# A change to a kernel

A Trainium2 kernel in raw Bass. Each change is traced through the code before it is run; then its result is given, and at the end why.

## The inputs

From the reference program:

~~~python
D_MODEL = 1024
BATCH = 1
SEQ = 256
DEPTH = 2
GRID_W = 64
CTX_LEN = 256
N_BRANCH = 3
BRANCH_W = 1024
Q_BLOCK = 128
EPS = 1e-6
ROPE_BASE = 10000.0
NEG_INF = -1e30
MLA_HEADS = 8
MLA_NOPE = 64
MLA_ROPE = 32
MLA_V = 128
MLA_Q_RANK = 384
MLA_KV_RANK = 256
DIFF_HEADS = 8
DIFF_HD = 64
DIFF_V = 2 * DIFF_HD
SWA_HEADS = 16
SWA_KV_HEADS = 4
SWA_GROUP = SWA_HEADS // SWA_KV_HEADS
SWA_HD = 64
WINDOW = 128
IN_SPLITS = (MLA_Q_RANK, MLA_KV_RANK, MLA_ROPE,
             DIFF_HEADS * 2 * DIFF_HD, DIFF_HEADS * 2 * DIFF_HD, DIFF_HEADS * DIFF_V,
             SWA_HEADS * SWA_HD, SWA_KV_HEADS * SWA_HD, SWA_KV_HEADS * SWA_HD,
             N_BRANCH * BRANCH_W, N_BRANCH * D_MODEL)
D_IN = sum(IN_SPLITS)
DEPTH_2 = 4
N_MIXERS = 3
CHUNK = 128
A_WIDTH = 2 * D_MODEL
A_GROUPS = 8
A_GROUP_DIM = A_WIDTH // A_GROUPS
HEAD_DIM = 128
B_HEADS = D_MODEL // HEAD_DIM
B_PATTERNS = ((128, 1), (512, 4), (2048, 16))
N_B_GROUPS = len(B_PATTERNS)
B_WIDTH = B_HEADS * HEAD_DIM
def setup_inputs(seed=0):
    out = dict(first_inputs(seed))
    for name, value in second_inputs(seed + 1).items():
        if name != "x":
            out[name + "_2"] = value
    return out
def setup_inputs(seed=0):
    import zlib
    import numpy as np
    out = dict(_drawn_inputs(seed))
    spreads = {}
    factors = {'b_mod': 3.304,
     'norm_g': 3.666,
     'mla_q_norm': 8.0,
     'mla_kv_norm': 8.0,
     'diff_subln': 6.383,
     'swa_sink': 8.0,
     'b_q_gain_2': 5.345,
     'b_k_gain_2': 6.35}
    for name, (base, spread) in spreads.items():
        noise = np.random.default_rng([zlib.crc32(name.encode()), seed]).standard_normal(out[name].shape)
        drawn = base * np.exp(spread * noise) if base else spread * noise
        out[name] = __import__('jax').numpy.asarray(drawn.astype(out[name].dtype))
    for name, factor in factors.items():
        out[name] = (out[name] * factor).astype(out[name].dtype)
    return out
~~~

## The kernel

This version passes the check below. Parts that the changes do not touch are left out, as marked.

~~~python
import math
from contextlib import ExitStack
import concourse.bass as bass
import numpy as np
from concourse import mybir
F32 = mybir.dt.float32
F32R = mybir.dt.float32r
ALU = mybir.AluOpType
ACT = mybir.ActivationFunctionType
AX_X = mybir.AxisListType.X
P = 128
D = 1024
KD = D // P
CTX_TILES = (0, 1)
LAT_TILES = (2, 3)
ALL_TILES = CTX_TILES + LAT_TILES
# ... lines 17 to 23 left out
OFF_SQ, OFF_SKV, OFF_Z, OFF_GM = 3744, 4768, 5280, 8352
# ... lines 25 to 32 left out
FIRST_LANDING = (7, 11, 8, 12, 5, 9, 6, 10, 0, 1, 2, 3, 4, 8, 12, 11, 0, 1, 2, 3, 4)
LAG = 3
PV_LAG = LAG + 2
PT_SLOTS = {0: 3, 1: 3, 2: 4}
NM_RING = 32
# ... lines 38 to 49 left out
    VEC[_name] = _at
    _at += _rows
# ... lines 52 to 57 stand in the diff
    def __init__(self, nc, ctx, known):
        self.nc, self.ctx, self.known = nc, ctx, known
        self.sems, self.count, self.seen = {}, {}, {}
    def sem(self, name):
        if name not in self.sems:
            self.sems[name] = self.ctx.enter_context(self.nc.semaphore(name))
        return self.sems[name]
    def up(self, name, key=None):
        self.count[name] = self.count.get(name, 0) + 1
        self.seen[name, key] = (name, self.count[name])
        return self.sem(name), 1
    def same(self, name, key, other):
        self.seen[name, key] = (other, self.count[other])
    def emptying(self, name, key, job):
        self.seen[name, key] = ("emptied", job)
    def at(self, name, key=None):
        if not self.known:
            return self.sem(name), 1
        other, value = self.known[name, key]
        if other == "emptied":
            return self.emptied(value)
        return self.sem(other), value
# ... lines 80 to 85 left out
    def filled(self, key):
        b, n = self.bank(key)
        return self.sem(f"bank{b}_filled"), n
    def emptied(self, key):
        b, n = self.bank(key)
        return self.sem(f"bank{b}_emptied"), n
    def empties(self, key):
        return self.sem(f"bank{self.bank(key)[0]}_emptied"), 1
class Unit:
    def __init__(self, kind, key, tiles, left, src, rows, col, width, **more):
        self.kind, self.key, self.tiles, self.left, self.width = kind, key, tiles, left, width
# ... lines 97 to 99 left out
        self.more = more
        self.at = []
        self.riders = []
        self.pfirst = self.plast = None
def plan():
# ... lines 105 to 107 left out
    def gemm(*args, **more):
        return place(Unit(*args, **more))
    riding = [(sums, m) for sums in (modulation_unit(*lj) for lj in SUMMED) for m in range(D // (P * KT))]
    def place(u):
        u.pfirst = len(to_split)
        for n, chunk in enumerate(u.chunks):
            u.at.append(len(chunks))
            if u.kind != "mod":
                to_split.append(len(chunks))
            chunks.append(chunk)
            if u.key in CARRIERS and n % 2:
                sums, m = riding.pop(0)
                sums.at.append(len(chunks))
                u.riders.append((n, sums, m))
                chunks.append(sums.chunks[m])
        u.plast = len(to_split) - 1
        steps.append(("gemm", u, None))
        if u.riders and u.riders[-1][2] == len(u.riders[-1][1].chunks) - 1:
            steps.append(("modulation",) + u.riders[-1][1].key[1:])
        if u.kind == "rope":
            steps.append(("rotate", u))
        return u
# ... lines 130 to 134 left out
    for l in (0, 1):
        qt = ALL_TILES if l == 0 else LAT_TILES
        w_in = ("w_in", l)
# ... lines 138 to 170 left out
            steps.append(("small",))
        gemm("z", ("z", l, 0, 0), qt, ("h", l), w_in, D, OFF_Z, 512, j=0, l=l, r=0, head=(l, 0, qt))
# ... lines 173 to 181 stand in the diff
                gemm("gm", ("gm", l, r, j), qt, ("h", l), w_in, D, OFF_GM + D * r + 512 * j, 512, j=j,
                     across=l == 0)
            if r == 2:
                steps.append(("gates", l, (0, 1) if l == 0 else (1,)))
            for j in range(2):
                if r == 2 and j == 1:
                    steps.append(("turn_acc", l, qt, 0))
                gemm("branch", ("t", l, r, j), qt, ("y", l, r), ("w_branch", l, r), D, 512 * j, 512, j=j, r=r, l=l,
                     across=l == 0)
# ... lines 191 to 225 left out
            gemm("update", ("o", l, j), qt, ("acc", l), ("w_out", l), D, 512 * j, 512, j=j, l=l, by_tile=renewing)
# ... lines 227 to 229 left out
        kind, j = i % 3, i // 3
# ... lines 231 to 313 left out
def program(nc, dram, out, known):
    ctx = ExitStack()
    with ctx:
        S = Signals(nc, ctx, known)
# ... lines 318 to 320 left out
        def place(name, shape, dt=F32, at=None):
            size = 4 * int(np.prod(shape[1:]))
            where = top[0] if at is None else at
            if at is None:
                top[0] += (size + 31) // 32 * 32
            return nc.alloc_sbuf_tensor_at(name, shape, dt, offset=where)
        X_AT = top[0]
        X = place("x", [P, 4, D])
        H_AT = top[0]
        HH = place("h_high", [P, KD, 512], F32R)
        HL = place("h_low", [P, KD, 512], F32R)
# ... lines 332 to 337 left out
        PTS_AT = top[0]
# ... lines 339 to 341 left out
        R = top[0]
        K16 = 16384
# ... lines 344 to 350 left out
        KL_X = place("k_low_by_x", [P, 8, 512], F32R, at=X_AT)
        Q_PARTS = place("q_parts", [P, 4, 4, 2, P], F32R, at=R + 4 * K16)
        KL_Q = place("k_low_by_q", [P, 16, 256], F32R, at=R)
        KL_Y = place("k_low_by_y", [P, 4, 512], F32R, at=R + 3 * K16)
        KL_ACC = place("k_low_by_acc", [P, 4, 512], F32R, at=R + 4 * K16)
        KL_K = place("k_low_by_k", [P, 4, 512], F32R, at=R + K16 + K16 // 2)
# ... lines 357 to 364 stand in the diff
        YL = place("y_low", [P, KD, 512], F32R, at=R + K16)
        MC = place("mla_c", [P, 4, QR + KVR + ROT], at=R + 3 * K16 + 20480)
        CH = place("c_high", [P, 5, 512], F32R, at=R + 3 * K16)
        CL = place("c_low", [P, 5, 512], F32R, at=R + 3 * K16 + 10240)
        XN = place("x_normed", [P, 4, D], at=R + 3 * K16)
        G = place("g", [P, 4, D], at=R + 2 * K16)
# ... lines 371 to 408 left out
        COND = place("cond", [P, KD, 2])
# ... lines 410 to 423 left out
        RL = place("row_inverse", [P, 2, 2, 16])
# ... lines 425 to 432 left out
        banks = [ctx.enter_context(nc.psum_tensor(f"bank{b}", [P, 512], F32)) for b in range(8)]
# ... lines 434 to 447 left out
        def ps(key):
            return banks[S.bank(key)[0]]
# ... lines 450 to 478 left out
        first = len(FIRST_LANDING)
# ... lines 480 to 519 left out
        def left_all(left, k):
            return (HH[:, k, :], HL[:, k, :]) if left[0] == "h" else (YH[:, k, :], YL[:, k, :])
# ... lines 522 to 528 left out
        def left_ready(left, k, t=None):
# ... lines 530 to 533 left out
            if left[0] == "h" and left[1] == 1:
                return S.at("spare_read", ("turn", "hs", (0 if t in CTX_TILES else 4) + k // 2))
            if left[0] == "h":
                return S.emptied(("turn", "h2", left[1] - 2, k // 2))
            if left[0] == "c":
# ... lines 539 to 544 stand in the diff
                return S.at("acc_split", k)
            if left[0] == "acc":
# ... lines 547 to 581 left out
        def q_scale(u):
            return {"dq": SCALE[1], "sq": SCALE[2]}.get(u.more["name"])
        def chunk_src(c):
            (src, k, kt, col, width) = chunks[c]
            w = dram[src[0]]
# ... lines 587 to 592 stand in the diff
        def _(sp):
            def rows(name, src, at, count, which):
# ... lines 595 to 622 left out
        def _(pool):
            by_key = {u.key: u for u in units}
            def load(dst, src, name):
                pool.dma_start(dst, src).then_inc(S.sem(name), 16)
# ... lines 627 to 662 left out
            def spread_keys(l):
                for b in range(2):
                    pool.wait_ge(*S.at("rope_parted", (("sk", l), b)))
                for part in (KH, KL_K):
                    for m in range(2):
                        own, other = slice(64 * m, 64 * m + 64), slice(64 - 64 * m, 128 - 64 * m)
                        pool.dma_start(part[other, 1:4:2, :],
                                       part[own, 0:4:2, :]).then_inc(S.sem(f"keys_spread{l}"), 16)
# ... lines 671 to 680 left out
            def part_queries(l, qt):
                todo = items(l, 0, qt)
                pool.wait_ge(*S.at("c_normed", (l, "q")))
                for i in range(0, len(todo), 2):
                    t, h = todo[i]
                    q = QT[0:MQ, h:h + 2, P * t:P * t + P]
                    high, low = q_pair(i)
# ... lines 688 to 690 left out
                    nc.gpsimd.tensor_copy(high, q).then_inc(*S.up("q_high", (l, i)))
                    pool.wait_ge(*S.at("q_high", (l, i)))
                    nc.gpsimd.tensor_tensor(low, q, high.bitcast(F32), ALU.subtract).then_inc(*S.up("q_parted", (l, i)))
            def sliding(l, qt):
                for t in qt:
                    for g in range(2):
                        hs = slice(8 * g, 8 * g + 8)
                        first = 8 * (2 * (t - qt[0]) + g) % NM_RING
# ... lines 699 to 701 left out
                        nc.gpsimd.tensor_tensor(ES[:, t % 2, hs], SINK[:, l, hs], NM[:, first:first + 8, 0],
                                                ALU.add).then_inc(*S.up("sink_moved", (l, t, g)))
            def load_window(l, qt):
                for t in qt:
# ... lines 706 to 711 stand in the diff
            rows("kv_norm", dram["mla_kv_norm"].rearrange("l (k p) -> (l k) p", p=P), VEC["kv_norm"], 4, 0)
            rows("subln", dram["diff_subln"], VEC["subln"], 2, 0)
# ... lines 714 to 742 left out
            for m in range(2):
                pool.wait_ge(*S.filled(("s", 0, 1, ALL_TILES[-1], DH - 1, m)))
            pool.wait_ge(S.sem("acc_saved"), 16)
            load(ACC_T[:, :, :].rearrange("p k n -> p (k n)"), acc_spill, "acc_back")
            load_window(0, ALL_TILES)
# ... lines 748 to 750 left out
                rotate(("sq", 0, j))
# ... lines 752 to 757 stand in the diff
            spread_rotated(1)
# ... lines 759 to 767 left out
                rotate(("sq", 1, j))
# ... lines 769 to 774 stand in the diff
                    load(BGROW[:, n, g, :], dram[name][0, g:g + 1, 0:ROT].to_broadcast([P, ROT]), "b_mask_landed")
            load(FNORM[:, :], dram["final_norm"].unsqueeze(0).to_broadcast([P, D]), "b_mask_landed")
            def load_spatial(j):
                load(WS[:, :, :], dram["a_w_s_2"][j].rearrange("g i j -> i g j"), "spatial_landed")
            def load_gain(j):
                load(GAIN[:, :], dram["a_v_gain_2"][j:j + 1, :].to_broadcast([P, 2048]), "gain_landed")
            pool.wait_ge(*S.filled(("turn", "acc", 1, KD - 1)))
# ... lines 782 to 795 left out
        def _(pe):
# ... lines 797 to 820 left out
            def gemm_by_tile(u):
                step = 0
                for t in u.tiles:
                    b = take("wide", (u.key, t))
                    for n, (src, k0, kt, col, width) in enumerate(u.chunks):
# ... lines 826 to 832 left out
                        for kk in range(kt):
                            k = k0 + kk
                            once(left_ready(u.left, k, t))
                            high, low = left_high_low(u.left, k, t)
# ... lines 837 to 847 left out
            def gemm_by_side(u):
                open_banks = {}
                step = 0
                for side in (CTX_TILES, LAT_TILES):
                    for n, (src, k0, kt, col, width) in enumerate(u.chunks):
# ... lines 853 to 859 left out
                        for t in side:
# ... lines 861 to 863 left out
                            for kk in range(kt):
                                k = k0 + kk
                                once(left_ready(u.left, k, t))
                                high, low = left_high_low(u.left, k, t)
# ... lines 868 to 878 left out
            def gemm(u, turned):
# ... lines 880 to 906 left out
                for n, (src, k0, kt, col, width) in enumerate(u.chunks):
# ... lines 908 to 914 left out
                    if u.more.get("tail") and n in (1, 2):
                        l, r, qt = u.more["tail"]
                        done = len(items(l, r, qt))
                        if n == 1:
                            attend(l, r, qt, done, done + LAG)
# ... lines 920 to 926 stand in the diff
                    for t in u.tiles:
                        if n == 0:
                            open_banks[t] = take(u.more.get("pool", "wide"), (u.key, t))
                        b = open_banks[t]
                        for kk in range(kt):
                            k = k0 + kk
                            once(left_ready(u.left, k, t))
# ... lines 934 to 941 stand in the diff
                                mm = pe.matmul(o, wl, high, start=False, stop=(k == u.kt - 1))
                                continue
                            wh, wl = WH[:, slot, kk, 0:width], WL[:, slot, kk, 0:width]
                            pe.matmul(o, high, wh, start=(k == 0), stop=False)
                            pe.matmul(o, high, wl, start=False, stop=False)
                            mm = pe.matmul(o, low, wh, start=False, stop=(k == u.kt - 1))
# ... lines 948 to 957 left out
            def gemm_turned(u):
# ... lines 959 to 961 left out
                for n, (src, k0, kt, col, width) in enumerate(u.chunks):
# ... lines 963 to 967 left out
                    for b in range(last + 1):
# ... lines 969 to 972 left out
                        for kk in range(kt):
# ... lines 974 to 976 left out
                            high, low = HH[:, k, a:512], HL[:, k, a:512]
# ... lines 978 to 987 left out
            def keys_and_values(u):
# ... lines 989 to 1003 left out
                for side, tiles in (("ctx", CTX_TILES), ("lat", LAT_TILES)):
                    b = take("wide", (u.key, side))
                    for t in tiles:
                        o = banks[b][:, 256 * (t % 2):256 * (t % 2) + 256]
                        for k in range(u.kt):
                            high, low = left_high_low(u.left, k, t)
# ... lines 1010 to 1036 left out
            def turn(key, parts, pool="turn", after=()):
                for event in after:
                    once(S.at(*event))
                b = take(pool, key)
                for src, col in parts:
                    p, m = src.shape
                    mm = pe.transpose(banks[b][0:m, col:col + p], src, IDENT[0:p, 0:p])
                mm.then_inc(*fills(b))
# ... lines 1045 to 1108 left out
                          [(("turn", "c", l, k), [(MC[:, t, P * k:P * k + P], P * t) for t in tiles], "turn4",
                            [("c_normed", (l, part))]) for k in C_PIECES[part]])
                if part == "kv":
                    rot = slice(QR + KVR - NOPE, QR + KVR + ROT)
                    turn_late(3, [(("turn", "rot", l), [(MC[:, t, rot], P * t) for t in tiles], "turn4",
                                   [("k_rot", l)])])
# ... lines 1115 to 1141 left out
            def attend(l, r, qt, start=FIRST, stop=None):
                todo = items(l, r, qt)
                width = VALUE[r]
                for i in range(start, stop or len(todo)):
                    if r == 0 and i % 2 == 0 and i < len(todo):
                        for n in (i, i + 1):
# ... lines 1148 to 1151 left out
                            high, low = (part[:, n % 2, :] for part in q_pair(n))
# ... lines 1153 to 1155 left out
                            pe.matmul(banks[b][:, 0:nk], high, kl, start=False, stop=True).then_inc(*fills(b))
# ... lines 1157 to 1180 left out
                    if r == 2 and i % 2 == 0 and PV_LAG < i < len(todo):
                        pair_values(l, todo, i - PV_LAG - 1)
                    if LAG <= i < len(todo) + LAG:
                        t, h = todo[i - LAG]
                        pe.wait_ge(*S.at("probs", (l, r, t, h)))
                        pr = probs_at(r, i - LAG)
# ... lines 1187 to 1194 stand in the diff
                        g, gn = h // GROUP[r], h % GROUP[r]
                        if gn == 0:
# ... lines 1197 to 1212 left out
            def pair_values(l, todo, n):
# ... lines 1214 to 1230 left out
                    for m in range(2):
                        S.same("pt_used", (l, 2, n + m), f"bank{b}_filled")
# ... lines 1233 to 1247 stand in the diff
            def turn_acc(l, qt, half):
                if l == 0:
# ... lines 1250 to 1387 left out
        def _(act):
            prepared = [0]
# ... lines 1390 to 1396 stand in the diff
                tables[0] += 1
# ... lines 1398 to 1401 left out
            def prepare(upto):
                while prepared[0] < min(upto, len(to_split)):
                    n = prepared[0]
                    c = to_split[n]
                    _, _, kt, _, width = chunks[c]
                    raw, landed = landing(c)
                    act.wait_ge(*landed)
                    act.wait_ge(*S.at("w_used", to_split[n - PART_SLOTS] if n >= PART_SLOTS else last_in_part[n]))
                    nc.scalar.activation(WH[:, n % PART_SLOTS, 0:kt, 0:width], raw[:, 0:kt, 0:width],
                                         ACT.Copy).then_inc(*S.up("w_high", c))
                    prepared[0] += 1
            def take_spare():
                n = spares[0]
                spares[0] += 1
                if n >= 2:
                    act.wait_ge(*S.nth("spare_read", n - 1))
                return spare(n)
            def gemm(u, turned):
                if turned and turns_inside(u):
                    prepare(u.plast + PART_SLOTS - 1)
                    turn_qk(turned)
                    turned = None
                if u.kind == "mod":
                    if u.key[2] == 3:
                        prepare(1)
                    take_modulation(u.key)
                    if u.key[2] == 3:
                        prepare(2)
                    return
# ... lines 1431 to 1436 stand in the diff
                for n, t in enumerate(u.tiles):
                    take_out(u, t)
                    if turned:
                        turn_piece(turned, n)
                if turned:
                    for n in range(len(u.tiles), len(turned.tiles)):
                        turn_piece(turned, n)
                if u.key in before_norm:
                    prepare(u.plast + PART_SLOTS + 1)
                if u.key[0] == "z" and u.key[2:] == (0, 0):
                    load_table(ACT.Exp)
# ... lines 1448 to 1475 left out
            def take_modulation(key):
# ... lines 1477 to 1480 left out
                nc.scalar.copy(MODROW[0:98, :], ps((key, 0))[0:98, 0:256]).then_inc(*S.empties((key, 0)))
# ... lines 1482 to 1488 left out
            def take_out(u, t):
                w = u.width
                for key in ((u.key, t),):
# ... lines 1492 to 1515 left out
                    if u.kind == "mla_c":
                        off = u.more["off"]
                        nc.scalar.copy(MC[:, t, off:off + w], src[:, 0:w]).then_inc(*S.empties(key))
                    elif u.kind == "mla_q":
                        st = stage(stage_no[key])
                        nc.scalar.copy(st[:, 0:w], src[:, 0:w]).then_inc(*S.empties(key))
                        if t in CTX_TILES:
                            S.emptying("staged", key, key)
                    elif u.kind == "mla_kv":
                        j = u.more["j"]
                        if t == "keys":
# ... lines 1527 to 1529 left out
                            last.then_inc(*S.up("turned_high", key))
                            continue
                        nc.scalar.copy(V[:, 0:2, 256 * j:256 * j + 256],
                                       src.rearrange("p (t f) -> p t f", t=2)).then_inc(*S.empties(key))
                    elif u.kind == "value":
                        j = u.more["j"]
                        nc.scalar.copy(V[:, t, 512 * j:512 * j + w], src[:, 0:w]).then_inc(*S.empties(key))
                    elif u.kind == "z" and u.key[2:] == (0, 0):
# ... lines 1538 to 1544 stand in the diff
                    elif u.kind == "a_v":
                        j = u.more["j"]
                        nc.scalar.activation(VV[:, t - 2, 512 * j:512 * j + 512], src[:, :], ACT.Identity,
                                             **x_scale(u, t)).then_inc(*S.up("a_v_out", key))
                        nc.scalar.activation(take_spare(), src[:, :], ACT.Square,
# ... lines 1550 to 1569 left out
                    elif u.kind == "b_z":
                        j = u.more["j"]
                        nc.scalar.activation(YB[:, t - 2, 512 * j:512 * j + 512], src[:, :],
                                             ACT.Sigmoid, **x_scale(u, t)).then_inc(*S.up("b_sigmoid", key))
# ... lines 1574 to 1577 left out
                    elif u.kind == "c_z":
                        j = u.more["j"]
                        nc.scalar.activation(YC[:, t - 2, 512 * j:512 * j + 512], src[:, :],
                                             ACT.Sigmoid, **x_scale(u, t)).then_inc(*S.up("c_sigmoid", key))
            def vectors():
                for n, (dst, rows) in enumerate(((VCOL, NVEC), (VCOL2, NVEC2))):
                    act.wait_ge(*S.filled(("vec", n)))
                    nc.scalar.copy(dst[:, :], ps(("vec", n))[:, 0:rows]).then_inc(*S.empties(("vec", n)))
            def condition():
# ... lines 1587 to 1589 left out
                nc.scalar.activation(SIGC[:, :, :], src, ACT.Sigmoid).then_inc(*S.empties("cond"))
# ... lines 1591 to 1691 left out
            def high(key, dst, src, scale=None):
# ... lines 1693 to 1698 left out
            def turn_h2(i, half):
                if not half:
                    prepare(by_key[last_unit[i]].pfirst + 2 + PART_SLOTS)
                for k in (4 * half, 4 * half + 2):
# ... lines 1703 to 1708 left out
                    last.then_inc(*S.up("turned_high", key))
                if half:
                    prepare(by_key[first_unit[i]].pfirst + 2 + PART_SLOTS)
            def mla_norm(l, part, tiles):
# ... lines 1713 to 1720 left out
                act.wait_ge(*S.at("c_variance", (l, part)))
                nc.scalar.activation(STAT[:, 1, at + tiles[0]:at + 4], STAT[:, 1, at + tiles[0]:at + 4],
                                     ACT.Sqrt).then_inc(*S.up("c_deviation", (l, part)))
# ... lines 1724 to 1731 left out
                    high(("turn", "rot", l), KH[NOPE:MQ, 0, :], ps(("turn", "rot", l))[NOPE:MQ, :])
# ... lines 1733 to 1751 left out
            def attend(l, r, qt, start=FIRST, stop=None):
# ... lines 1753 to 1756 left out
                for i in range(start, stop or len(todo) + (LAG if r < 2 else PV_LAG + 1)):
# ... lines 1758 to 1781 left out
                    if r == 2 and i % 8 == 2 and i > 8:
                        tt, hh = todo[i - LAG]
                        hs = slice(hh - 7, hh + 1)
                        act.wait_ge(*S.at("sink_moved", (l, tt, hh // 8)))
                        nc.scalar.activation(ES[:, tt % 2, hs], ES[:, tt % 2, hs],
                                             ACT.Exp).then_inc(*S.up("sink_exp", (l, tt, hh // 8)))
                    if r < 2 and LAG <= i < len(todo) + LAG and (r == 1 or (i - LAG) % 2):
                        turned(l, r, todo, i - LAG)
            def turned(l, r, todo, n):
# ... lines 1791 to 1795 left out
                act.wait_ge(*S.filled(key))
# ... lines 1797 to 1808 stand in the diff
                for t in tiles:
# ... lines 1810 to 1820 left out
            def turn_y(l, r, qt):
                a = P * qt[0]
                for k in range(KD):
                    if k == 4:
# ... lines 1825 to 1830 stand in the diff
                    prepare(by_key[("t", l, 2, 1)].pfirst + 1 + PART_SLOTS)
                a = P * qt[0]
                for k in range(4 * half, 4 * half + 4):
                    key = ("turn", "acc", l, k)
                    if l == 0:
                        act.wait_ge(*S.at("acc_summed", (0, 2, k % 4, half)))
                        nc.scalar.activation(AH_G[:, k, :], ACC_T[:, k, :],
                                             ACT.Copy).then_inc(*S.up("turned_high", key))
# ... lines 1839 to 1850 left out
            def gates(l, kinds):
                for s in kinds:
                    for j in range(2):
                        key = ("gate", l, s, j)
                        act.wait_ge(*S.filled(key))
                        nc.scalar.copy(gate(l, s, j), halves(ps(key)[:, :])).then_inc(*S.empties(key))
# ... lines 1857 to 1868 left out
            def a_split(i, t):
                act.wait_ge(*S.at("a_v_normed", (i, t)))
                nc.scalar.activation(VVH[:, t - 2, :], VV[:, t - 2, :], ACT.Copy).then_inc(*S.up("a_v_high", (i, t)))
            def a_mix(i, j):
                pass
            def turn_wide(i, q):
                for h in range(2):
                    k = 4 * q + 2 * h
                    key = ("turn", "wide", i, k // 2)
                    if i == 2:
# ... lines 1879 to 1883 left out
                        last.then_inc(*S.up("turned_high", key))
# ... lines 1885 to 1940 left out
        def _(dve):
# ... lines 1942 to 1950 left out
            def prepare(upto):
                while prepared[0] < min(upto, len(to_split)):
                    c = to_split[prepared[0]]
                    _, _, kt, _, width = chunks[c]
                    dve.wait_ge(*S.at("w_high", c))
                    s = prepared[0] % PART_SLOTS
                    raw, _ = landing(c)
                    if prepared[0] < PART_SLOTS:
                        dve.wait_ge(*S.at("w_used", last_in_part[PART_SLOTS + prepared[0]]))
                    v.tensor_tensor(WL[:, s, 0:kt, 0:width], raw[:, 0:kt, 0:width],
                                    WH[:, s, 0:kt, 0:width].bitcast(F32), ALU.subtract).then_inc(*S.up("w_low", c))
                    prepared[0] += 1
                    if c in carried:
                        add_modulation(*carried[c])
            def add_modulation(c, sums, m):
# ... lines 1966 to 1977 left out
                for kk in range(KT):
                    k = KT * m + kk
                    for s in sides:
                        part, scale = mod_sums(l, j)[:, s, :], COND[:, k, s:s + 1]
# ... lines 1982 to 1991 left out
            def low(key, dst, src, hi, scale=None):
                dve.wait_ge(*S.at("turned_high", key))
# ... lines 1994 to 1999 left out
            def gemm(u, turned):
                if turned and turns_inside(u):
                    prepare(u.plast + PART_SLOTS - 1)
                    turn_qk(turned)
                    turned = None
                if u.kind == "mod":
                    return
                if u.key == ("o", 0, 1):
                    renew(u)
                    return
                prepare(u.plast + (1 if u.key[0] == "sv" else PART_SLOTS))
                if u.kind == "rope":
                    return
                for n, t in enumerate(u.tiles):
                    take_out(u, t)
                    if turned:
                        turn_piece(turned, n)
                if turned:
                    for n in range(len(u.tiles), len(turned.tiles)):
                        turn_piece(turned, n)
                if u.key in before_norm:
                    prepare(u.plast + PART_SLOTS + 1)
# ... lines 2022 to 2043 left out
            def take_out(u, t):
                for key in ((u.key, t),):
# ... lines 2046 to 2049 left out
                    if kind == "mla_kv":
                        if t == "keys":
                            l = u.more["l"]
                            dve.wait_ge(*S.at("turned_high", key))
# ... lines 2054 to 2074 left out
                    elif kind in ("z", "a_z"):
                        sg = spare(spares[0])
# ... lines 2077 to 2089 stand in the diff
                            y = U[:, t - 2, cols]
                            name, k2 = "wide_gated", (u.more["i"], t, j)
                        if kind == "z" and u.more["r"] == 1:
# ... lines 2093 to 2331 left out
            def split_h(which):
# ... lines 2333 to 2346 left out
                for k in which:
# ... lines 2348 to 2352 left out
                    dve.wait_ge(*S.at("turned_high", key))
                    v.tensor_tensor(HL[:, k, :], spare(spares[0] + k - which[0]), HH[:, k, :].bitcast(F32),
                                    ALU.subtract).then_inc(*S.up("spare_read", key))
# ... lines 2356 to 2358 left out
            def turn_h2(i, half):
                if not half:
                    prepare(by_key[last_unit[i]].pfirst + 2 + PART_SLOTS)
                for k in (4 * half, 4 * half + 2):
                    key = ("turn", "h2", i, k // 2)
                    dve.wait_ge(*S.at("turned_high", key))
# ... lines 2365 to 2372 left out
            def mla_norm(l, part, tiles):
                _, cols, at = C_PART[part]
                a, b = at + tiles[0], at + 4
                dve.wait_ge(*S.at("c_squares", (l, part)))
                v.tensor_scalar(STAT[:, 1, a:b], STAT[:, 0, a:b], 1.0 / (cols.stop - cols.start), EPS, ALU.mult,
                                ALU.add).then_inc(*S.up("c_variance", (l, part)))
                dve.wait_ge(*S.at("c_deviation", (l, part)))
# ... lines 2380 to 2382 left out
                ins.then_inc(*S.up("c_normed", (l, part)))
# ... lines 2384 to 2426 left out
                attend(l, r, qt, 0, FIRST)
# ... lines 2428 to 2434 stand in the diff
                        t, h = todo[i]
# ... lines 2436 to 2452 left out
                    if r != 1 and LAG <= i < len(todo) + LAG and (i - LAG) % 2 == 0:
# ... lines 2454 to 2456 left out
                        nk = P * len(key_tiles(t))
                        if n >= PT_SLOTS[r]:
# ... lines 2459 to 2465 stand in the diff
                    combine(l, stop - 1, *todo[stop - 1])
# ... lines 2467 to 2475 left out
            def outputs(l, r, t, g):
                n = GROUP[r]
# ... lines 2478 to 2494 stand in the diff
                        f = slice(w * h, w * h + w)
                        ins = v.scalar_tensor_tensor(out=Y[:, t, f], in0=src[:, h, :], scalar=RL[:, t % 2, 0, h:h + 1],
                                                     in1=ACC[:, t, f], op0=ALU.mult, op1=ALU.mult)
                    ins.then_inc(*S.empties(key))
                    S.emptying("y_gated", (l, 0, t, 0), key)
# ... lines 2500 to 2511 left out
            def head_norm(l, qt):
                a = 8 * qt[0]
                v.tensor_scalar(STAT[:, 1, a:32], STAT[:, 0, a:32], 1.0 / P, EPS, ALU.mult,
                                ALU.add).then_inc(*S.up("head_variance", l))
# ... lines 2516 to 2527 stand in the diff
            def turn_acc(l, qt, half):
# ... lines 2529 to 2531 left out
                for k in range(4 * half, 4 * half + 4):
                    key = ("turn", "acc", l, k)
                    if l == 0:
                        dve.wait_ge(*S.at("turned_high", key))
                        v.tensor_tensor(AL[:, k, :], ACC_T[:, k, :], AH_G[:, k, :].bitcast(F32),
                                        ALU.subtract).then_inc(*S.up("acc_split", k))
# ... lines 2538 to 2573 left out
            def a_split(i, t):
                dve.wait_ge(*S.at("a_v_high", (i, t)))
                v.tensor_tensor(VVL[:, t - 2, :], VV[:, t - 2, :], VVH[:, t - 2, :].bitcast(F32),
                                ALU.subtract).then_inc(*S.up("a_v_split", (i, t)))
# ... lines 2578 to 2588 left out
            def turn_wide(i, q):
                for h in range(2):
                    k = 4 * q + 2 * h
                    key = ("turn", "wide", i, k // 2)
                    if i == 2:
                        dve.wait_ge(*S.at("turned_high", key))
# ... lines 2595 to 2624 left out
            def b_attend():
                todo = [(t, h) for t in LAT_TILES for h in range(BH)]
                for i in range(FIRST, len(todo) + B_LAG + 3):
                    if i == 8:
                        prepare(by_key[("x2", 1, 0)].pfirst + PART_SLOTS)
                    if i < len(todo):
                        t, h = todo[i]
                        if i >= 4:
                            tt, hh = todo[i - 4]
                            dve.wait_ge(*S.filled(("bpt", tt, hh, 1 if tt == 3 else 0)))
                        b_maximum(i, t, h)
                    if i >= B_LAG + 3 and todo[i - B_LAG - 3][1] % 4 == 3:
                        t, g = todo[i - B_LAG - 3][0], todo[i - B_LAG - 3][1] // 4
                        hs = slice(4 * g, 4 * g + 4)
# ... lines 2639 to 2730 left out
~~~

## The check

Each version is built for the chip and then run in the instruction-level simulator with its race detector on. The run must end, and the outputs must be finite and agree with the reference within bounds. A version can fail by a data race, a semaphore race, a deadlock, NaN or inf, wrong values, a read of memory that it has not written, or a refusal by the build. The simulator fills memory that was never written with NaN and refuses most reads of bytes that still belong to an earlier tile. The race detector takes semaphore waits and drains, with what follows from them, as order. Queue order serves between TensorE's matmuls and transposes, except in the row-tile case below; on another engine it does not order a compute instruction's write after an earlier compute instruction's read, whatever the distance. It also counts as data races, when nothing orders them, two engines on one PSUM bank and 32-partition quadrant, reads included; two matmuls from different row tiles of one tiling mode into one bank and quadrant; and two Pool instructions in which different Q7 cores both read or both write the same 16 partitions, the cores being counted from each operand's start partition. A wait on an engine's compute instruction covers its earlier compute instructions. Most reads of SBUF or PSUM bytes last written under another tensor's name are refused, padding included.

## Change 1, to the kernel above

~~~diff
--- before.py
+++ after.py
@@ -52,6 +52,8 @@
 NVEC = _at
 VEC2 = {"b_s": 0, "c_scale": 16, "b_q": 32, "b_k": 35}
 NVEC2 = 38
+def z_blocks(l, r, qt):
+    return range(4) if r == 2 else qt
 def summed_sides(l, j):
     return (1,) if l and j > 3 else (0, 1)
 class Signals:
@@ -173,9 +175,10 @@
         with_turn(pend.pop(0))
         def finish(r):
             if r:
-                gemm("z", ("z", l, r, 0), qt, ("h", l), w_in, D, OFF_Z + D * r, 512, j=0, l=l, r=r, tail=(l, r, qt))
-            gemm("z", ("z", l, r, 1), qt, ("h", l), w_in, D, OFF_Z + D * r + 512, 512, j=1, l=l, r=r,
-                 tail=None if r else (l, r, qt))
+                gemm("z", ("z", l, r, 0), z_blocks(l, r, qt), ("h", l), w_in, D, OFF_Z + D * r, 512, j=0, l=l, r=r,
+                     tail=(l, r, qt), across=r == 2, first=P * qt[0])
+            gemm("z", ("z", l, r, 1), z_blocks(l, r, qt), ("h", l), w_in, D, OFF_Z + D * r + 512, 512, j=1, l=l, r=r,
+                 tail=None if r else (l, r, qt), across=r == 2, first=P * qt[0])
             for j in range(2):
                 if j == 1:
                     steps.append(("turn_y", l, r, qt))
@@ -357,8 +360,11 @@
         V = place("v", [P, 4, D], at=R + 2 * K16)
         WINDOW = V[:, 0:2, 256:768]
         PTS_V = V[:, 2, 256:768]
-        OUT_V = V[:, 3, 256:768]
+        RECIP = place("row_inverses", [P, 2, 8, 4], at=R + 2 * K16 + 4 * (3 * D + 256))
+        RECIP_T = place("row_inverses_turned", [64, P], at=PTS_AT)
         Y = place("y", [P, 4, D], at=R + 3 * K16)
+        YT = place("y_turned", [P, KD, 512], at=R + 3 * K16)
+        RB = {0: place("row_inverses_by_x", [P, KD, 512], at=X_AT), 1: place("row_inverses_lat", [P, KD, 256], at=X_AT)}
         ACC = place("acc", [P, 4, D], at=R + 4 * K16)
         ACC_T = place("acc_turned", [P, KD, 512], at=R + 4 * K16)
         YH = place("y_high", [P, KD, 512], F32R, at=R)
@@ -539,6 +545,8 @@
                 return S.emptied(("turn", "c", left[1], k))
             if left[0] == "ckv":
                 return S.emptied(("turn", "c", left[1], 3 + k))
+            if left[0] == "y" and left[2] == 2:
+                return S.at("y_parted", (left[1], k))
             if left[0] == "y":
                 return S.emptied(("turn", "y", left[1], left[2], k))
             if left[0] == "acc" and left[1] == 0:
@@ -587,6 +595,7 @@
             for i in src[1:]:
                 w = w[i]
             return w[P * k:P * (k + kt), col:col + width].rearrange("(k p) n -> p k n", p=P)
+        inverses = nc.dram_tensor("row_inverses_kept", [2, 64 * P], F32, kind="Internal").ap()
         acc_spill = nc.dram_tensor("acc_spill", [P, 4 * D], F32, kind="Internal").ap()
         block = ctx.enter_context(nc.Block())
         @block.sync
@@ -706,6 +715,15 @@
                     for j in range(2):
                         pool.wait_ge(*S.emptied((("t", l, 1, j), t)))
                 load(WINDOW, dram["k_swa_mask"].rearrange("t p f -> p t f"), "window_landed")
+            def spread_inverses(l, qt):
+                pool.wait_ge(*S.emptied(("inverses", l)))
+                load(inverses[l].rearrange("(n q) -> n q", q=P), RECIP_T[:, :], f"inverses_kept{l}")
+                pool.wait_ge(S.sem(f"inverses_kept{l}"), 16)
+                kept = inverses[l].rearrange("(m k t q) -> m k t q", m=2, k=KD, t=4)
+                for m in range(2):
+                    load(RB[l][64 * m:64 * m + 64, :, :].rearrange("p k (t q) -> p k t q", q=P),
+                         kept[m:m + 1, :, qt[0]:4, :].to_broadcast([64, KD, len(qt), P]), f"inverses_landed{l}")
+                pool.wait_ge(*S.at("y_scaled", (l, KD - 1)))
             rows("b_mod", dram["b_mod"].rearrange("l (k p) -> (l k) p", p=P), VEC["b_mod"], 48, 0)
             rows("norm_g", dram["norm_g"].rearrange("l (k p) -> (l k) p", p=P), VEC["norm_g"], 16, 0)
             rows("q_norm", dram["mla_q_norm"].rearrange("l (k p) -> (l k) p", p=P), VEC["q_norm"], 6, 0)
@@ -752,6 +770,7 @@
             sliding(0, ALL_TILES)
             for h in (SH - 2, SH - 1):
                 pool.wait_ge(*S.filled(("s", 0, 2, ALL_TILES[-1], h, 0)))
+            spread_inverses(0, ALL_TILES)
             for t in ALL_TILES:
                 x = dram["ctx"] if t in CTX_TILES else dram["x"]
                 load(X[:, t, :], x[0, P * (t % 2):P * (t % 2) + P, :], f"x{t}_back")
@@ -769,6 +788,7 @@
             sliding(1, LAT_TILES)
             for h in (SH - 2, SH - 1):
                 pool.wait_ge(*S.filled(("s", 1, 2, LAT_TILES[-1], h, 0)))
+            spread_inverses(1, LAT_TILES)
             load(BMASK[:, :, :], dram["k_b_mask"].rearrange("g p f -> p g f"), "b_mask_landed")
             for n, name in enumerate(("b_q_gain_2", "b_k_gain_2")):
                 for g in range(NBG):
@@ -920,7 +940,7 @@
                         else:
                             attend(l, r, qt, done + LAG, done + PV_LAG)
                     if u.more.get("tail") and n == 3 and u.more["r"] == 2:
-                        turn_out(u.more["l"], u.more["tail"][2][-1], 1)
+                        turn_inverses(u.more["l"])
                     c = u.at[n]
                     pe.wait_ge(*S.at("w_low", c))
                     slot = part_of[c] % PART_SLOTS
@@ -934,8 +954,10 @@
                             high, low = left_high_low(u.left, k, t)
                             o = banks[b][:, 0:width]
                             if u.more.get("across"):
-                                high, low = left_all(u.left, k)
+                                a = u.more.get("first", 0)
+                                high, low = (part[:, a:512] for part in left_all(u.left, k))
                                 block = slice(P * t, P * t + P)
+                                o = banks[b][:, a:512]
                                 wh, wl = WH[:, slot, kk, block], WL[:, slot, kk, block]
                                 pe.matmul(o, wh, high, start=(k == 0), stop=False)
                                 pe.matmul(o, wh, low, start=False, stop=False)
@@ -1187,8 +1209,6 @@
                         turn(("pt", l, r, t, h), [(pr[:, P * n:P * n + P], P * n) for n in range(len(key_tiles(t)))])
                     if r == 2 and i % 2 == 0 and i >= len(todo):
                         pair_values(l, todo, i - PV_LAG - 1)
-                    if r == 2 and i % 8 == 7 and i > 8:
-                        turn_out(l, todo[i - PV_LAG - 3][0], todo[i - PV_LAG - 3][1] // 8)
                     if r < 2 and i >= PV_LAG:
                         n_item = i - PV_LAG
                         t, h = todo[n_item]
@@ -1233,15 +1253,15 @@
                 else:
                     mm.then_inc(*S.up("pt_used", (l, 2, n)))
                     S.same("pt_used", (l, 2, n + 1), "pt_used")
-            def turn_out(l, t, g):
-                pe.wait_ge(*S.at("out_saved", (l, t, g)))
-                turn(("o", l, 2, t, g), [(OUT_V[:, P * q:P * q + P], P * q) for q in range(4)], "back")
+            def turn_inverses(l):
+                turn(("inverses", l), [(RECIP[:, :, :, :].rearrange("p m k t -> p (m k t)"), 0)], "back",
+                     [("inverted", (l, LAT_TILES[-1], 1))])
             def head_squares(l, tiles):
                 pass
             def head_norm(l, qt):
                 pass
             def turn_y(l, r, qt):
-                for half in range(2):
+                for half in range(2) if r < 2 else ():
                     turn_late(1 + half, [(("turn", "y", l, r, k), [(Y[:, t, P * k:P * k + P], P * t) for t in qt],
                                           "turn4", [("y_gated", (l, r, t, half)) for t in qt])
                                          for k in range(4 * half, 4 * half + 4)])
@@ -1390,7 +1410,6 @@
             spares = [0]
             known_rstd = set()
             mods = []
-            outs = []
             tables = [0]
             def load_table(func):
                 n = tables[0]
@@ -1431,6 +1450,11 @@
                 if u.key == ("o", 0, 1):
                     renew(u)
                     return
+                if u.key[0] == "z" and u.key[2:] == (2, 0):
+                    prepare(u.plast + 2)
+                    key = ("inverses", u.key[1])
+                    act.wait_ge(*S.filled(key))
+                    nc.scalar.copy(RECIP_T[:, :], ps(key)[0:64, 0:P]).then_inc(*S.empties(key))
                 prepare(u.plast + (1 if u.key[0] == "sv" else PART_SLOTS))
                 if u.kind == "rope":
                     return
@@ -1538,7 +1562,8 @@
                         nc.scalar.activation(ACC[:, t, 0:512], src[:, :],
                                              ACT.Sigmoid).then_inc(*S.up("z_sigmoid", key))
                     elif u.kind in ("z", "a_z"):
-                        nc.scalar.activation(take_spare(), src[:, :], ACT.Sigmoid,
+                        a = u.more.get("first", 0) if u.more.get("across") else 0
+                        nc.scalar.activation(take_spare()[:, a:512], src[:, a:512], ACT.Sigmoid,
                                              **x_scale(u, t)).then_inc(*S.up("spare_written", key))
                     elif u.kind == "gm":
                         nc.scalar.activation(gated_sum(u, t)[1], src[:, :], ACT.Sigmoid).then_inc(*S.empties(key))
@@ -1797,12 +1822,10 @@
                 nc.scalar.copy(turned_at(r, n)[:, 0:nk], ps(key)[:, 0:nk]).then_inc(*S.empties(key))
             def save_out(l, t, h):
                 key = ("ot", l, t, h // 8)
-                if outs:
-                    act.wait_ge(*S.filled(("o",) + outs[-1]))
-                outs.append((l, 2, t, h // 8))
+                k = 4 * (h // 8)
                 act.wait_ge(*S.filled(key))
-                nc.scalar.copy(OUT_V, ps(key)[:, :]).then_inc(*S.empties(key))
-                S.emptying("out_saved", (l, t, h // 8), key)
+                nc.scalar.copy(YT[:, k:k + 4, P * t:P * t + P],
+                               ps(key)[:, :].rearrange("p (k q) -> p k q", k=4)).then_inc(*S.empties(key))
             def head_squares(l, tiles):
                 if tiles == LAT_TILES[-1:]:
                     prepare(by_key[("z", l, 1, 0)].pfirst + 1 + PART_SLOTS)
@@ -1825,6 +1848,11 @@
                         prepare(by_key[("gm", l, r, 1)].pfirst + 1 + PART_SLOTS)
                     key = ("turn", "y", l, r, k)
                     col = VEC["subln"] + l
+                    if r == 2:
+                        act.wait_ge(*S.at("y_scaled", (l, k)))
+                        nc.scalar.activation(YH[:, k, a:512], YT[:, k, a:512],
+                                             ACT.Copy).then_inc(*S.up("turned_high", key))
+                        continue
                     high(key, YH[:, k, a:512], ps(key)[:, a:512], scale=VCOL[:, col:col + 1] if r == 1 else None)
             def turn_acc(l, qt, half):
                 if half == 0:
@@ -2077,13 +2105,21 @@
                         spares[0] += 1
                         dve.wait_ge(*S.at("spare_written", key))
                         if kind == "z":
-                            ins = v.tensor_tensor(sg, sg, src[:, :], ALU.mult)
+                            a = u.more["first"] if u.more.get("across") else 0
+                            sg = sg[:, a:512]
+                            ins = v.tensor_tensor(sg, sg, src[:, a:512], ALU.mult)
                         else:
                             ins = v.scalar_tensor_tensor(out=sg, in0=src[:, :], scalar=RSTD[:, t - 2:t - 1], in1=sg,
                                                          op0=ALU.mult, op1=ALU.mult)
                         ins.then_inc(*S.empties(key))
                         dve.wait_ge(*S.emptied(key))
-                        if kind == "z":
+                        if kind == "z" and u.more["r"] == 2:
+                            l = u.more["l"]
+                            for tt in ALL_TILES if l == 0 else LAT_TILES:
+                                dve.wait_ge(*S.emptied(("ot", l, tt, j)))
+                            y = YT[:, 4 * j + t, a:512]
+                            name, k2 = "y_gated", (l, 2, t, j)
+                        elif kind == "z":
                             y = Y[:, t, cols]
                             name, k2 = "y_gated", (u.more["l"], u.more["r"], t, j)
                         else:
@@ -2428,7 +2464,7 @@
             def attend(l, r, qt, start=FIRST, stop=None):
                 todo = items(l, r, qt)
                 last_in_group = lambda n: todo[n][1] % GROUP[r] == GROUP[r] - 1
-                for i in range(start, stop or len(todo) + PV_LAG + (2 if r < 2 else 5)):
+                for i in range(start, stop or len(todo) + PV_LAG + (2 if r < 2 else 0)):
                     if i == (len(todo) // 2 + 2 if l and r < 2 else len(todo)):
                         prepare(by_key[("z", l, r, 0 if r else 1)].pfirst + PART_SLOTS)
                     if i < len(todo):
@@ -2459,7 +2495,7 @@
                             dve.wait_ge(*S.at("pt_used", (l, r, n - PT_SLOTS[r])))
                         dve.wait_ge(*S.filled(key))
                         v.tensor_copy(turned_at(r, n)[:, 0:nk], ps(key)[:, 0:nk]).then_inc(*S.empties(key))
-                    n = i - PV_LAG - (2 if r < 2 else 5)
+                    n = i - PV_LAG - (2 if r < 2 else 0)
                     if n >= 0 and last_in_group(n):
                         outputs(l, r, todo[n][0], todo[n][1] // GROUP[r])
                 if r == 1 and stop == len(todo):
@@ -2478,17 +2514,17 @@
                 hs = slice(n * g, n * g + n)
                 key = ("o", l, r, t, g)
                 w = VALUE[r]
-                if r != 2:
-                    dve.wait_ge(*S.filled(key))
                 sums = LS[:, t % 2, 0, hs]
                 if r == 2:
                     dve.wait_ge(*S.at("sink_exp", (l, t, g)))
                     link(v.tensor_tensor(RL[:, t % 2, 1, hs], sums, ES[:, t % 2, hs], ALU.add))
                     S.same("sink_added", (l, t, g), "vector_step")
-                    sums = RL[:, t % 2, 1, hs]
+                    v.reciprocal(RECIP[:, :, 4 * g:4 * g + 4, t].rearrange("p m k -> p k m"),
+                                 RL[:, t % 2, 1, hs].rearrange("p (k m) -> p k m", m=2)
+                                 ).then_inc(*S.up("inverted", (l, t, g)))
+                    return
+                dve.wait_ge(*S.filled(key))
                 link(v.reciprocal(RL[:, t % 2, 0, hs], sums))
-                if r == 2:
-                    dve.wait_ge(*S.filled(key))
                 src = ps(key)[:, :].rearrange("p (h f) -> p h f", h=n)
                 if (r, g) == (0, 0):
                     for h in range(n):
@@ -2516,12 +2552,26 @@
                 dve.wait_ge(*S.at("head_deviation", l))
                 link(v.reciprocal(STAT[:, 2, a:32], STAT[:, 1, a:32]))
                 prepare(by_key[("z", l, 1, 0)].pfirst + 2 + PART_SLOTS)
+            def scale_y(l, k, a):
+                dve.wait_ge(*S.at("y_gated", (l, 2, k % 4, k // 4)))
+                v.tensor_tensor(YT[:, k, a:512], YT[:, k, a:512], RB[l][:, k, :],
+                                ALU.mult).then_inc(*S.up("y_scaled", (l, k)))
             def turn_y(l, r, qt):
                 a = P * qt[0]
+                if r == 2:
+                    dve.wait_ge(S.sem(f"inverses_landed{l}"), 32)
+                    scale_y(l, 0, a)
                 for k in range(KD):
                     if k == 4:
                         prepare(by_key[("gm", l, r, 1)].pfirst + 1 + PART_SLOTS)
                     key = ("turn", "y", l, r, k)
+                    if r == 2:
+                        if k + 1 < KD:
+                            scale_y(l, k + 1, a)
+                        dve.wait_ge(*S.at("turned_high", key))
+                        v.tensor_tensor(YL[:, k, a:512], YT[:, k, a:512], YH[:, k, a:512].bitcast(F32),
+                                        ALU.subtract).then_inc(*S.up("y_parted", (l, k)))
+                        continue
                     col = VEC["subln"] + l
                     low(key, YL[:, k, a:512], ps(key)[:, a:512], YH[:, k, a:512],
                         scale=VCOL[:, col:col + 1] if r == 1 else None)
~~~

### Trace

1. The hunks in order:
   - `z_blocks`: four blocks for r == 2, otherwise `qt`.
   - Plan: the z units of r = 2 become `across`, with `first=P * qt[0]`.
   - Places: OUT_V goes. RECIP [P,2,8,4] lies in the bytes of `v` row 3, from float 256. RECIP_T [64,P] is at PTS_AT, YT over `y`, RB[l] at X_AT.
   - `left_ready` for ("y", l, 2) becomes `y_parted`.
   - DRAM `row_inverses_kept` is new, with `spread_inverses` on Pool and two calls.
   - PE: `turn_inverses` replaces `turn_out`; the across matmul takes columns a:512; `turn_y` is empty for r == 2.
   - ACT: copies the inverses bank to RECIP_T, runs sigmoid over a:512, `save_out` writes YT, and YH comes from YT.
   - DVE: gates YT in place, attend loses its 5-step lag, `outputs` writes RECIP, `scale_y` multiplies by RB, and YH is subtracted from YT to give YL.

2. Across z gemm. For l = 0, a = 0: four banks of [128,512], with stationary block `P * t` in 0..511 of the chunk. For l = 1, a = 256: `high` is [128,256] and `o = banks[b][:, 256:512]`, so the shapes agree. Is `left_ready` defined for t = 0, 1 in layer 1? It returns `spare_read` of ("turn","hs", k // 2), written for the context side that layer 1's keys and values also use. Four wide banks are already opened for layer 0's four tiles. The bias a = 256 is repeated in the sigmoid and the multiply, so no unwritten half bank is read.

3. `save_out` into YT. For h // 8 = 0, k = 4 * 0 = 0, it fills YT[:, 0:4, P*t:P*t+P]; for h // 8 = 1, rows 4:8. With t = 0..3 in layer 0, all columns 0:512 are written; in layer 1, columns 256:512. z block t of j gates YT[:, 4*j + t, a:512] after waiting `S.emptied(("ot", l, tt, j))` for each query tile. Every element read there was written under YT's name. Older readers of `y` are the PE turns of r = 1, whose banks ACT has waited on in its own `turn_y`. That place closes.

4. Head order. Channel 64*h + f of a turned row has k = h // 2 and m = h % 2. RECIP is written through `"p (k m) -> p k m", m=2`, transposed to (m k), into rows `4 * g:4 * g + 4`. For g = 1, h = 8 gives k = 4, m = 0, which is right. The DRAM view `(m k t q)` with t = 4 and row (m k t) = 64 rows agrees with the transpose's output order. Partition half 64*m gets `kept[m:m + 1, :, qt[0]:4, :]`, broadcast to 64. The values would be right.

5. Waits on that route. PE waits `inverted` (l, 3, 1) and transposes. ACT waits `filled`, writes RECIP_T and empties. Pool waits `emptied`, stores, waits 16, then loads two halves. DVE waits 32 on `inverses_landed{l}`. The Trainium skill's DMA page says that only the full increment means all data landed; 32 is the full count of two DMAs on that semaphore, so no partial count meets it. Pool then waits `y_scaled` at k = 7 before X is reloaded, so RB is not overwritten early. DVE feeds `scale_y` from `y_gated`, ACT waits `y_scaled`, DVE waits `turned_high`, and PE waits `y_parted`: no cycle shows.

6. RECIP_T over the probability slots: could pair values still be read? `turn_inverses` is issued at n == 3 of the tail unit, after the n == 2 call that runs `attend` to its end. ACT's wait on that bank covers PE's earlier reads. It closes.

7. Who writes RECIP before the transpose reads it? The read is `RECIP[:, :, :, :].rearrange("p m k t -> p (m k t)")`, all 64 floats per partition, with no dependence on l. The writer is `RECIP[:, :, 4 * g:4 * g + 4, t]`, one t per call.
   - Layer 0: t = 0, 1, 2, 3 and g = 0, 1, so 8 calls of 8 floats make 64. All are covered.
   - Layer 1: `qt = LAT_TILES`, so t = 2, 3 only: 4 calls, 32 floats. The other 32, at t = 0 and 1, are not written in this layer.

8. Do layer 0's values still stand in those 32 floats, under RECIP's name? RECIP occupies bytes R + 32768 + 13312 to R + 32768 + 13568, which are V[:, 3, 256:320]. In layer 1 the value gemm runs `nc.scalar.copy(V[:, t, 512 * j:512 * j + w], ...)`. The differential branch has 8 * 128 = 1024 value columns, so j = 0 covers V[:, 3, 0:512], with tile 3 among the keys. That write lands over RECIP under the name `v`. G, at the same R + 2 * K16, also holds gates in layer 1 between the two uses. The sliding values, 256 wide, leave floats 256 onward alone.

9. At layer 1's `turn_inverses`, t = 0 and 1 of each (m, k) group therefore hold bytes last written under another name, read through `row_inverses`. Does any added line fill them? No memset or other RECIP write appears in the diff, and a left-out line cannot name a tensor first created by this diff. The rows for t = 0, 1 are never used afterwards (`qt[0]:4` drops them), but the transpose reads them all the same, and the check refuses such a read.

10. Remaining places. The `outputs` reciprocal reads RL after `link`, whose body is left out; its name and former use put the step's wait there. The transpose writes [64,128] fp32 into one bank, which is legal. The DVE inputs YT and RB both start at partition 0. ACT reads PSUM partitions 0:64. None of these gives an earlier fault.

11. Weighing: layer 0 has complete coverage and printed waits. The partial write of RECIP in layer 1, against a full-width read over bytes rewritten as `v`, is met on every schedule. The expected first failure is the refused read at layer 1's inverse transpose.

Verdict before the run: it reads memory that it has not written, or goes out of bounds (chance of passing: 5 in 100).

### Result

The version passed the check.

## Why change 1 passed

A near version failed with a data race:

~~~text
RaceCondition: Single-core race (core 0)
WRITE(g_86) without proper synchronization with prior op READ(row_inverses_turned_73) that updates inverses_kept1 to 16, but this WRITE only waited on inverses_kept1 >= 0. The prior op is SDMA packets on SWDGE queue 0 (qPoolDynamic) engines 0,1,2,3,4,5,6,7,8,9,10,11,12,13,14,15 (#54 on engine 0).
Prior Instruction I-2152 :  PL DMACopy wait:S[bank7_emptied]>=52 out=[dt.float32@row_inverses_kept_set+8192:[[128, 64], [1, 128]]] in=[dt.float32@row_inverses_turned_73_set:[[128, 64], [1, 128]]] queue=qPoolDynamic mode=Copy oob_is_err=True cce_op=AluOpType.bypass single_packet=False ant_dge_precooked=False  update:S[inverses_kept1]+=16
[cut]
~~~

From that version to this one:

~~~diff
--- before.py
+++ after.py
@@ -362,5 +362,5 @@
         PTS_V = V[:, 2, 256:768]
         RECIP = place("row_inverses", [P, 2, 8, 4], at=R + 2 * K16 + 4 * (3 * D + 256))
-        RECIP_T = place("row_inverses_turned", [64, P], at=R + 2 * K16 + 4 * (3 * D + 320))
+        RECIP_T = place("row_inverses_turned", [64, P], at=PTS_AT)
         Y = place("y", [P, 4, D], at=R + 3 * K16)
         YT = place("y_turned", [P, KD, 512], at=R + 3 * K16)
~~~

The easiest place to break is `RECIP_T`: Pool's DMA to DRAM still reads it after ACT has moved on. The near version put it at float `3 * D + 320` of the bytes shared by `V` and `G`. Its message names WRITE(g_86) against the DMA read of row_inverses_turned, with the write having waited only on `inverses_kept1 >= 0`. The writer is not printed. Likely it is the r = 2, j = 0 gate unit of layer 1, which the plan takes before the `turn_y` step where DVE waits for `inverses_landed1` at 32.

`at=PTS_AT` moves the buffer out of `G`. On entry, PE issues `turn_inverses` after the last `attend` part, and ACT's `S.filled(key)` covers PE's earlier reads of those slots. On exit, Pool waits `inverses_kept{l}` at 16 before it loads `RB`, and DVE waits for both loads. Later work behind `y_scaled` or `y_parted` therefore follows the DMA's read; PE's r = 2 branch products, for one, need `y_parted`.

`RECIP` may stay in the `V`/`G` bytes. Its reader is the PE transpose, and ACT waits for that bank before it takes out the z and gate units. The transpose's stale t = 0 and 1 rows in layer 1 are dropped by `qt[0]:4`.

On a chip. No chip run of this version is shown, and a pass in the simulator leaves that open.

The trace in hindsight. Step 9 went wrong: "the check refuses such a read". Steps 7 and 8 count correctly: layer 1 writes 32 of 64 floats, and the value copy covers `V[:, 3, 256:320]`. The stated rule refuses most such reads, not all, and the run did not refuse this transpose; no printed line or message explains this, so the checker's tracking there stays unknown. What the code did show is that these rows reach no used result. Certainty on every schedule was unwarranted.

Step 6 checked only the earlier readers of `RECIP_T`. It never asked what overwrites it while Pool's DMA reads, which is the near version's fault; step 5 had the needed waits but applied them only to `RB`.

Step 2 left its question half closed. For t = 0 the wait names the context side, while `part[:, a:512]` reads the latent side; an earlier layer 1 unit had already waited for that side. Step 8's claim that `G` holds gates between the two uses rests on no printed line.

To carry over. When a small staging buffer read by a DMA is laid over reused bytes, find the next writer under every overlapping name and check that it follows the DMA's completion semaphore, not just the copy that filled the buffer.
